# A change to a kernel

A Trainium2 kernel in raw Bass. Each change is traced through the code before it is run; then its result is given, and at the end why.

## The inputs

From the reference program:

~~~python
D_MODEL = 1024
BATCH = 1
SEQ = 1024
DEPTH = 1
CHUNK = 64
EPS = 1e-6
GDN_HEADS = 8
GDN_DK = 64
GDN_DV = 64
CONV_K = 4
GDN_QK = GDN_HEADS * GDN_DK
GDN_V = GDN_HEADS * GDN_DV
GDN_CONV_W = 2 * GDN_QK + GDN_V
FOX_HEADS = 8
FOX_DH = 64
FOX_W = FOX_HEADS * FOX_DH
Q_BLOCK = 128
N_BRANCH = 2
SPLIT_SIZES = (GDN_CONV_W, GDN_V, GDN_HEADS, GDN_HEADS,
               FOX_W, FOX_W, FOX_W, FOX_W, FOX_HEADS,
               N_BRANCH * D_MODEL)
D_IN = sum(SPLIT_SIZES)
kernel_name = "hybrid_gdn_fox_gated_merge"
_drawn_inputs = setup_inputs
def setup_inputs(seed: int = 0) -> dict:
    key = jax.random.key(seed)
    ks = jax.random.split(key, 20)
    f32 = jnp.float32
    nrm = lambda k, shape, scale: jax.random.normal(k, shape, f32) * scale
    gain = lambda k, shape: 1.0 + 0.02 * jax.random.normal(k, shape, f32)
    dt = jnp.exp(jax.random.uniform(ks[5], (DEPTH, GDN_HEADS), f32,
                                    math_log(0.001), math_log(0.1)))
    return {
        'x': jax.random.normal(ks[0], (BATCH, SEQ, D_MODEL), f32),
        'norm_w': gain(ks[1], (DEPTH, D_MODEL)),
        'w_in': nrm(ks[2], (DEPTH, D_MODEL, D_IN), D_MODEL ** -0.5),
        'gate_b': nrm(ks[3], (DEPTH, N_BRANCH * D_MODEL), 0.02),
        'conv_w': nrm(ks[4], (DEPTH, CONV_K, GDN_CONV_W), CONV_K ** -0.5),
        'a_log': jnp.log(jax.random.uniform(ks[6], (DEPTH, GDN_HEADS), f32, 1.0, 16.0)),
        'dt_bias': dt + jnp.log(-jnp.expm1(-dt)),
        'gdn_norm_w': gain(ks[7], (DEPTH, GDN_DV)),
        'f_bias': 2.0 + 0.1 * jax.random.normal(ks[8], (DEPTH, FOX_HEADS), f32),
        'fox_qn_w': gain(ks[9], (DEPTH, FOX_DH)),
        'fox_kn_w': gain(ks[10], (DEPTH, FOX_DH)),
        'fox_on_w': gain(ks[11], (DEPTH, FOX_DH)),
        'w_up_gdn': nrm(ks[12], (DEPTH, GDN_V, D_MODEL), GDN_V ** -0.5),
        'w_up_fox': nrm(ks[13], (DEPTH, FOX_W, D_MODEL), FOX_W ** -0.5),
        'w_out': nrm(ks[14], (DEPTH, D_MODEL, D_MODEL), D_MODEL ** -0.5),
        'final_norm_w': gain(ks[15], (D_MODEL,)),
    }
def setup_inputs(seed=0):
    import zlib
    import numpy as np
    out = dict(_drawn_inputs(seed))
    spreads = {}
    factors = {'norm_w': 3.235,
     'gate_b': 8.0,
     'gdn_norm_w': 8.0,
     'f_bias': 3.153,
     'fox_qn_w': 8.0,
     'fox_kn_w': 8.0,
     'fox_on_w': 8.0,
     'final_norm_w': 2.86}
    for name, (base, spread) in spreads.items():
        noise = np.random.default_rng([zlib.crc32(name.encode()), seed]).standard_normal(out[name].shape)
        drawn = base * np.exp(spread * noise) if base else spread * noise
        out[name] = __import__('jax').numpy.asarray(drawn.astype(out[name].dtype))
    for name, factor in factors.items():
        out[name] = (out[name] * factor).astype(out[name].dtype)
    return out
~~~

## The kernel

This version passes the check below. Parts that the changes do not touch are left out, as marked.

~~~python
import math
from contextlib import ExitStack
import concourse.bass as bass
from concourse import mybir
F32 = mybir.dt.float32
F32R = mybir.dt.float32r
I32 = mybir.dt.int32
ALU = mybir.AluOpType
ACT = mybir.ActivationFunctionType
ds = bass.ds
P = 128
HALF = 512
# ... lines 13 to 18 left out
def program(nc, x, norm_w, w_in, gate_b, conv_w, a_log, dt_bias, gdn_norm_w, f_bias,
            fox_qn_w, fox_kn_w, fox_on_w, w_up_gdn, w_up_fox, w_out, final_norm_w, out):
    _, S, D = x.shape
    H = a_log.shape[1]
    KT = D // P
    NT = S // P
    PAIRS = H // 2
    CONV = conv_w.shape[1]
# ... lines 27 to 34 left out
    QKV_T = QKV // P
# ... lines 36 to 39 left out
    up_view = [w_up_gdn[0].rearrange("(k p) n -> p k n", p=P), w_up_fox[0].rearrange("(k p) n -> p k n", p=P)]
    rows_dram = nc.dram_tensor("rows_scratch", [3, H, S], F32, kind="Internal").ap()
# ... lines 42 to 54 left out
    with ctx:
        def sem(name):
            return ctx.enter_context(nc.semaphore(name))
        def sb(name, shape, dt=F32, where=ctx):
            return where.enter_context(nc.sbuf_tensor(name, shape, dt))
        pj = ctx.enter_context(nc.psum_tensor("pj", [P, 2, HALF], F32))
        pa = ctx.enter_context(nc.psum_tensor("pa", [P, 2, HALF], F32))
        pb = ctx.enter_context(nc.psum_tensor("pb", [P, 2, HALF], F32))
        pc = ctx.enter_context(nc.psum_tensor("pc", [P, 2, HALF], F32))
# ... lines 64 to 85 left out
        def load_w(sp, m, col, slot):
            if not (isinstance(m, int) and m < 2):
                sp.wait_ge(w_ready, m - 1)
            sp.dma_start(w_raw[:, slot], w_view[:, :, ds(col, P)]).then_inc(w_loaded[slot], 16)
        def loads_of(m2, slot):
            return 16 * (m2 + 1) + (16 * (SMALL_DMAS - 1) if slot == 0 else 0)
        def split_hi(act, m, m2, slot):
# ... lines 93 to 95 left out
            nc.scalar.activation(w_hi[:, slot], w_raw[:, slot], ACT.Copy).then_inc(w_hi_done, 1)
# ... lines 97 to 100 left out
        def project(pe, n, slot, half, k, banks=2):
# ... lines 102 to 105 left out
            o = pj[:, half * (banks - 1)]
# ... lines 107 to 216 left out
        TILE_M = [None] + [PAIRS + p for p in range(PAIRS)] + list(range(PAIRS)) + [2 * PAIRS + p for p in range(PAIRS)]
# ... lines 218 to 240 left out
        def half_rows(n):
            return slice(DH * n, DH * n + DH)
# ... lines 243 to 254 left out
        with nc.Block() as block:
            @block.sync
            def _(sp):
# ... lines 258 to 267 left out
                for dst, src in ((gdn_nw[0:DH], gdn_norm_w), (gdn_nw[DH:P], gdn_norm_w),
# ... lines 269 to 273 left out
                    sp.dma_start(dst, src[0].rearrange("(p o) -> p o", o=1)).then_inc(consts_loaded, 16)
# ... lines 275 to 294 left out
                for n, rows in enumerate((crow[32:32 + H], crow[0:H], crow[64:64 + H])):
                    to = rows_dram[n].rearrange("(b a) s -> a b s", b=2) if n < 2 else rows_dram[n]
                    sp.dma_start(to, rows).then_inc(rows_stored, 16)
# ... lines 298 to 301 left out
                for n, src in enumerate((rows_dram[0], rows_dram[1], ln_dram[0])):
# ... lines 303 to 326 left out
                for b in range(2):
                    for p in range(PAIRS):
                        sp.dma_start(at[half_rows(side(b, p)), :, p], ee_heads[b, p]).then_inc(at_loaded, 16)
                sp.wait_ge(er_stored, 16)
                def load_er(t):
# ... lines 332 to 335 left out
                    for b in range(2):
                        sp.dma_start(er_slot(t)[half_rows(b)],
# ... lines 338 to 350 left out
                def load_tt(t):
                    for b in range(2):
                        for c in range(2):
                            sp.dma_start(tinv[half_rows(b), t % 2, c], tt_chunk[b, 2 * t + c]).then_inc(tt_loaded[t % 2], 16)
# ... lines 355 to 362 left out
                for p in range(PAIRS):
                    for b in range(2):
                        row = (N_FOX + p) * P + DH * b
                        sp.dma_start(zg[half_rows(1 - b), p], fox_dram[row:row + DH, :]).then_inc(z_loaded, 16)
# ... lines 367 to 379 left out
            def _(pool):
# ... lines 381 to 396 left out
                def keep_lower(buf, made, keep):
                    for part in range(2):
                        rows = buf[:, 32 * part:32 * part + 32]
# ... lines 400 to 405 left out
            def _(act):
# ... lines 407 to 420 left out
                def high(t):
                    for b in range(2):
                        act.wait_ge(x_turned, 2 * t + b + 1)
                        nc.scalar.activation(h_hi[:, 4 * b:4 * b + 4, P * t:P * t + P],
                                             turn_banks[t % 2][:, b].rearrange("p (k c) -> p k c", c=P), ACT.Copy).then_inc(h_hi_done, 1)
# ... lines 426 to 432 left out
                nc.scalar.activation(w_hi[:, 0, :, 0:ROWS], w_raw[:, 0, :, 0:ROWS], ACT.Copy).then_inc(w_hi_done, 1)
# ... lines 434 to 444 left out
                def take_rows(half):
                    act.wait_ge(pj_done, 2 * half + 1)
                    nc.scalar.activation(u_row[0:ROWS, HALF * half:HALF * half + HALF], (pj, pc)[half][0:ROWS, 0], ACT.Identity,
                                         bias=bias_s[0:ROWS], scale=sgn[0:ROWS]).then_inc(pj_free, 1)
                def take_half(half, psum, count):
                    act.wait_ge(pj_done, count)
                    nc.scalar.activation(xc[:, CONV - 1 + HALF * half:CONV - 1 + HALF * half + HALF],
                                         psum, ACT.Copy).then_inc(pj_free, 1)
                take_rows(0)
                take_half(0, pj[:, 1], 2)
# ... lines 455 to 467 left out
                def take_qkv(n):
                    if n > 1:
                        take_half(1, pj[:, 1], 2 * n + 2)
                        next_hi(n)
                def take_spill(n, half):
# ... lines 473 to 479 left out
                    nc.scalar.activation(stage, pj[:, half], ACT.Copy).then_inc(pj_free, 1)
# ... lines 481 to 483 left out
                def silu_act(n):
# ... lines 485 to 487 left out
                    if n < N_CONV:
                        take_half(0, pj[:, 0], 2 * n + 3)
# ... lines 490 to 495 left out
                def squares(n):
                    act.wait_ge(silu_step, 2 * n)
                    src, dst = (kt, k_sq) if n <= PAIRS else (qt, q_sq)
# ... lines 499 to 504 left out
                    nc.scalar.activation(dst[:, p], src[:, p], ACT.Square).then_inc(sq_done, 1)
# ... lines 506 to 510 left out
                def take_kk(g):
# ... lines 512 to 517 left out
                    nc.scalar.activation(kk_st[:, g % 2].rearrange("p (t b x) -> p b t x", t=2, b=2),
                                         src[:, :, :].rearrange("p b (t x) -> p b t x", t=2), ACT.Copy).then_inc(kk_out, 1)
                def exp_wide(buf, before, done):
                    for part in range(2):
                        act.wait_ge(kept, before + part + 1)
                        rows = buf[:, HALF * 4 * part:HALF * 4 * part + HALF * 4]
# ... lines 524 to 553 left out
                def tile_operands(t):
                    act.wait_ge(k_turned, t + 1)
                    for x in (2 * t, 2 * t + 1):
                        for p in range(PAIRS):
                            last = nc.scalar.activation(ktail[:, x, p], pa[:, p // 2, chunk_cols(2 * (x % 2) + p % 2)], ACT.Copy,
# ... lines 559 to 561 left out
                    for x in (2 * t, 2 * t + 1):
                        for p in range(PAIRS):
                            for b in range(2):
                                last = nc.scalar.activation(vt[half_rows(b), p, chunk_cols(x)],
                                                            pc[half_rows(0), b, chunk_cols(PAIRS * (x % 2) + p)],
                                                            ACT.Copy, scale=tok3[half_rows(0), 2 + b, x, p:p + 1])
# ... lines 568 to 589 left out
                def o_norms(t):
                    o_t, sq_t, rs_t = (buf[:, :, tok_cols(t)] for buf in (qt, vt, kt))
# ... lines 592 to 601 left out
                for t in range(NT):
# ... lines 603 to 613 left out
                    nc.scalar.activation(by_bank(qt[:, :, tok_cols(t)]), o_banks(t)[:, :, 0:2 * P].rearrange("p g (a c) -> p g a c", c=P),
                                         ACT.Copy).then_inc(o_out, 1)
# ... lines 616 to 623 left out
            def _(dve):
# ... lines 625 to 638 left out
                def scaled(t):
# ... lines 640 to 642 left out
                    nc.vector.scalar_tensor_tensor(xs[:, t % 4], xt[:, t], stat[:, t:t + 1], nw_bc,
                                                   ALU.mult, ALU.mult).then_inc(xs_done, 1)
# ... lines 645 to 671 left out
                nc.vector.tensor_tensor(bias_s, bias_raw, sgn, ALU.mult).then_inc(vec_step, 1)
                dve.wait_ge(row_act, 1)
                nc.vector.tensor_scalar(coef, coef, -1.0, None, ALU.mult).then_inc(vec_step, 1)
                nc.vector.tensor_scalar(fox_nw["q"], fox_nw["q"], -(DH ** -0.5), None, ALU.mult).then_inc(vec_step, 1)
# ... lines 676 to 678 left out
                def row_sums():
# ... lines 680 to 682 left out
                    nc.vector.tensor_scalar(sp_row[0:ROWS], sp_row[0:ROWS], coef[0:ROWS], None, ALU.mult).then_inc(row_dve, 1)
                    dve.wait_ge(row_dve, 2)
                    nc.vector.tensor_tensor_scan(crow[0:ROWS], keep_row[0:ROWS], sp_row[0:ROWS], 0.0, ALU.mult, ALU.add).then_inc(row_dve, 1)
                def conv(n):
                    dve.wait_ge(pj_free, 2 * n + 4)
                    y = qkv[:, TILE_M[n]]
                    for d in range(CONV):
                        col = (CONV - 1 - d) * QKV_T + TILE_M[n]
                        tap = cst[:, col:col + 1]
                        src = xc[:, CONV - 1 - d:CONV - 1 - d + S]
                        if d == 0:
                            nc.vector.tensor_scalar(y, src, tap, None, ALU.mult).then_inc(conv_step, 1)
                        else:
                            dve.wait_ge(conv_step, CONV * (n - 1) + d)
                            nc.vector.scalar_tensor_tensor(y, src, tap, y, ALU.mult, ALU.add).then_inc(conv_step, 1)
# ... lines 698 to 709 left out
                    nc.vector.tensor_tensor(y, y, ebuf[:, :], ALU.mult).then_inc(silu_step, 1)
                done = [0]
                def substitute(count):
                    for _ in range(count):
# ... lines 714 to 719 left out
                        nc.vector.tensor_tensor(part, tm[:, j:j + 1, j + 1:C].broadcast_to([P, j, w]),
                                                tm[:, 0:j, j:j + 1].broadcast_to([P, j, w]), ALU.mult).then_inc(m_step, 1)
# ... lines 722 to 724 left out
                def spread(buf, part, left, right, done):
                    js = slice(32 * part, 32 * part + 32)
                    nc.vector.tensor_tensor(buf[:, js], left.unsqueeze(1).broadcast_to([P, 32, C]),
                                            right[:, js].unsqueeze(2).broadcast_to([P, 32, C]), ALU.subtract).then_inc(done, 1)
                for n in range(1, N_CONV + 1):
                    conv(n)
                    if n == 7:
# ... lines 732 to 734 left out
                        nc.vector.scalar_tensor_tensor(rr[:, 0], mq[:, 2], -0.5, mq[:, 1], ALU.mult, ALU.add).then_inc(r_done, 1)
                        nc.vector.scalar_tensor_tensor(rr[:, 1], mq[:, 2], 0.5, mq[:, 0], ALU.mult, ALU.add).then_inc(r_done, 1)
                        dve.wait_ge(r_done, 1)
                        nc.vector.tensor_tensor(rr[:, 0], rr[:, 0], mq[:, 0], ALU.add).then_inc(r_done, 1)
                    if n == 8:
                        dve.wait_ge(tokq_done, 4)
                        nc.vector.tensor_scalar(glr[:, 0], glr[:, 0], glv[:, :], None, ALU.mult).then_inc(tokq_done, 1)
# ... lines 742 to 746 left out
                    if n == 11:
                        dve.wait_ge(mq_loaded, 64)
                        nc.vector.scalar_tensor_tensor(rr[:, 2], mq[:, 3], -0.5, mq[:, 0], ALU.mult, ALU.add).then_inc(r_done, 1)
# ... lines 750 to 753 left out
                nc.vector.scalar_tensor_tensor(tm, tm, -1.0, dk, ALU.mult, ALU.mult).then_inc(m_step, 1)
                def tile_scores(t):
# ... lines 756 to 758 left out
                    nc.vector.tensor_tensor(scores, pb[:, :, 0:PAIRS * C].rearrange("p g (x i) -> p g x i", x=2), scores,
                                            ALU.mult).then_inc(at_done, 1)
                def scale_q(t):
                    dve.wait_ge(er_loaded[t % 2], 32 * (t // 2) + 32)
                    dve.wait_ge(kq_mm, t + 1)
                    nc.vector.tensor_tensor(qt[:, :, tok_cols(t)], qt[:, :, tok_cols(t)], er_slot(t),
                                            ALU.mult).then_inc(qg_done, 1)
# ... lines 766 to 788 left out
                def chunk(t, c):
# ... lines 790 to 793 left out
                    nc.vector.tensor_tensor(s_dec, now, gl[:, x].unsqueeze(2).broadcast_to([P, PAIRS, DH]),
                                            ALU.mult).then_inc(s_decay, 1)
# ... lines 796 to 798 left out
                    nc.vector.tensor_tensor(from_keys, pb[:, 0, 0:PAIRS * DH].rearrange("p (a d) -> p a d", d=DH),
                                            tok3[:, 0, x].unsqueeze(2).broadcast_to([P, PAIRS, DH]),
                                            ALU.mult).then_inc(r_step, 1)
# ... lines 802 to 814 left out
                def z_gate(p):
                    dve.wait_ge(zexp_done, 3 * p + 3)
                    nc.vector.scalar_tensor_tensor(zg[:, p], zg[:, p], gdn_nw, ebuf[:, :], ALU.mult,
                                                   ALU.mult).then_inc(zg_step, 1)
                def o_scale(t):
                    o_t = qt[:, :, tok_cols(t)]
                    dve.wait_ge(ors_done, 2 * t + 2)
                    nc.vector.tensor_tensor(o_t, o_t, kt[:, :, tok_cols(t)], ALU.mult).then_inc(o_normed, 1)
                def o_gate(first, last):
# ... lines 824 to 826 left out
                    nc.vector.tensor_tensor(zg[:, :, cols], qt[:, :, cols], zg[:, :, cols], ALU.mult)
# ... lines 828 to 850 left out
            def _(pe):
# ... lines 852 to 861 left out
                def project_half(n, half):
# ... lines 863 to 866 left out
                    o = (pj, pc)[half][used, n]
# ... lines 868 to 909 left out
                def key_products(o, t, col):
                    for p in range(PAIRS):
                        for b in range(2):
                            for c in range(2):
                                cols = chunk_cols(2 * t + c)
                                last = nc.tensor.matmul(o[half_rows(c), b, col + C * p:col + C * p + C],
                                                        kt[half_rows(b), p, cols], kt[half_rows(b), p, cols],
# ... lines 917 to 924 left out
                for n in range(2, N_CONV + 1):
# ... lines 926 to 933 left out
                    if n == 11:
# ... lines 935 to 937 left out
                        for b in range(2):
                            nc.tensor.matmul(pc[half_rows(b), 0, 0:C], tokq[:, 0], perm[:, b], start=True, stop=True)
                            nc.tensor.matmul(pc[half_rows(0), 0, chunk_cols(2 + b)], tokq[:, 2], perm[:, b],
                                             start=True, stop=True)
                            for p in range(0, PAIRS, 2):
                                nc.tensor.matmul(pc[half_rows(side(b, p)), 0, C:2 * C].rearrange("p (n a) -> p n a", a=PAIRS)[:, :, p:p + 2],
# ... lines 944 to 949 left out
                for n in range(N_Z, N_G):
                    project_tile(n)
                    if KQ_AT <= n < KQ_AT + NT:
# ... lines 953 to 957 left out
                        for x in (2 * t, 2 * t + 1):
                            for p in (0, 2, 1, 3):
                                for b in range(2):
                                    last = nc.tensor.matmul(pb[half_rows(side(b, p)), p // 2, chunk_cols(2 * (x % 2) + p % 2)],
                                                            kt[half_rows(b), p, chunk_cols(x)], qt[half_rows(b), p, chunk_cols(x)],
                                                            start=True, stop=True)
                        last.then_inc(kq_mm, 1)
                        for x in (2 * t, 2 * t + 1):
                            for p in (0, 2, 1, 3):
                                for b in range(2):
                                    last = nc.tensor.matmul(pa[half_rows(side(b, p)), p // 2, chunk_cols(2 * (x % 2) + p % 2)],
                                                            kt[half_rows(b), p, chunk_cols(x)], ident[half_rows(b), half_rows(b)],
                                                            start=True, stop=True)
                        last.then_inc(k_turned, 1)
                        for x in (2 * t, 2 * t + 1):
                            for p in range(PAIRS):
                                for b in range(2):
                                    last = nc.tensor.transpose(pc[half_rows(0), b, chunk_cols(PAIRS * (x % 2) + p)],
                                                               vt[half_rows(b), p, chunk_cols(x)], ident[half_rows(b), half_rows(b)])
# ... lines 977 to 983 left out
                def from_state(t, c):
# ... lines 985 to 996 left out
                    for p in range(PAIRS):
                        for b in range(2):
                            keys = nc.tensor.matmul(pb[half_rows(b), 0, chunk_cols(p)], kt[half_rows(b), p, cols],
                                                    now[half_rows(b), p], start=True, stop=True)
                            queries = nc.tensor.matmul(o_banks(t)[half_rows(1 - b), p // 2, chunk_cols(2 * (p % 2) + c)],
                                                       now[half_rows(b), p], qt[half_rows(b), p, cols],
# ... lines 1003 to 1005 left out
                def through(t, c):
# ... lines 1007 to 1009 left out
                    for p in (0, 2, 1, 3):
                        for b in range(2):
                            last = nc.tensor.matmul(pb[half_rows(side(b, p)), p // 2, U_COL + DH * (p % 2):U_COL + DH * (p % 2) + DH],
                                                    tinv[half_rows(b), t % 2, c, p],
                                                    vt[half_rows(b), p, chunk_cols(x)], start=True, stop=True)
                    last.then_inc(u_mm, 1)
                def from_values(t, c):
# ... lines 1017 to 1020 left out
                    for p in range(PAIRS):
                        for b in range(2):
                            rows = half_rows(side(b, p))
                            states = nc.tensor.matmul(pb[half_rows(b), p // 2, S_COL + DH * (p % 2):S_COL + DH * (p % 2) + DH],
                                                      ktail[rows, x, p], vt[rows, p, cols],
                                                      start=True, stop=True)
                            outs = nc.tensor.matmul(o_banks(t)[half_rows(1 - b), p // 2, chunk_cols(2 * (p % 2) + c)], vt[rows, p, cols],
# ... lines 1028 to 1061 left out
        mst = sb("mst", [P, HALF], where=st)
        gate = sb("gate", [P, HALF], where=st)
# ... lines 1064 to 1072 left out
        up_hi = sb("up_hi", [P, 2, PAIRS, P], F32R, where=st)
        up_lo = sb("up_lo", [P, 2, PAIRS, P], F32R, where=st)
        ya_hi = sb("ya_hi", [P, PAIRS, S], F32R, where=st)
        ya_lo = sb("ya_lo", [P, PAIRS, S], F32R, where=st)
        up_raw = sb("up_raw", [P, PAIRS, P], where=st)
        mpart = sb("mpart", [P, 2], where=st)
        onesr = sb("onesr", [P, 1], F32R, where=st)
        ngb = sb("ngb", [P, 2 * KT], where=st)
        with ExitStack() as own:
# ... lines 1082 to 1087 stand in the diff
        total = [[fa[:, 4 + n, HALF * b:HALF * b + HALF] for b in range(2)] for n in range(2)]
        merged = fa
        rbc, rbc_k = rv[:, 0], rv[:, 1]
        gate_b1, mst_b1 = fa[:, 5, 0:HALF], fa[:, 6, 0:HALF]
# ... lines 1092 to 1097 left out
        yb_hi, yb_lo = ya_hi, ya_lo
        score_banks = ((pa[:, 0], pb[:, 0]), (pa[:, 1], pc[:, 0]))
        pv_bank = pc[:, 1]
# ... lines 1101 to 1103 left out
        banks = (pj, pa, pb, pc)
# ... lines 1105 to 1109 left out
        const_made = sem("const_made")
        ya_hi_done = sem("ya_hi_done")
        ya_ready = sem("ya_ready")
        up_loaded = sem("up_loaded")
        up_hi_done = sem("up_hi_done")
        up_ready = sem("up_ready")
        up_done = sem("up_done")
        up_free = sem("up_free")
# ... lines 1118 to 1120 left out
        m_stored = sem("m_stored")
# ... lines 1122 to 1154 left out
        ma_loaded = [sem("ma_loaded0"), sem("ma_loaded1")]
# ... lines 1156 to 1195 left out
        def low_step(g):
            s = (g + 2) % PER
            return g + 2 + (5 - s if 2 <= s <= 4 and 0 <= g < STEPS - 2 else 0)
        def tiles_split(g):
# ... lines 1200 to 1205 stand in the diff
            return slice(DH * hh, DH * hh + DH)
        def slot(v):
            return (0, v) if v < 4 else (1, v - 4)
        def max_unit(i):
# ... lines 1210 to 1230 left out
        with nc.Block() as block:
            @block.sync
            def _(sp):
                def load_raw(tile):
                    sp.wait_ge(w_ready, N3 + tile)
# ... lines 1236 to 1247 stand in the diff
                def load_qk(p):
                    if p:
                        sp.wait_ge(qk_lo, 2 * p)
                    load_fox(fq, 0, p, q_loaded)
# ... lines 1252 to 1270 left out
                    sp.dma_start(y_dram[P * p:P * p + P, half_cols(h)], u_buf[:, half_cols(h)]).then_inc(y_stored[h], 16)
                def load_v(p):
                    if p:
                        sp.wait_ge(fsum_mm, p + 1)
# ... lines 1275 to 1282 stand in the diff
                load_fox(fz, 3, 0, fz_loaded)
                load_up(2)
                for g in range(STEPS + TAIL):
                    p, s = divmod(g, PER)
                    v = s - 1
# ... lines 1288 to 1301 left out
                    for t in ups_split(g - 1):
                        load_up(t + 3)
# ... lines 1304 to 1314 left out
                def load_ma(tile):
                    sp.dma_start(ma[:, tile % 2], m_dram[P * tile:P * tile + P, :]).then_inc(ma_loaded[tile % 2], 16)
# ... lines 1317 to 1321 left out
                for i in range(KT):
                    if KT + 3 + i < GATE_TILES:
                        load_raw(KT + 3 + i)
                        load_up(KT + 3 + i)
# ... lines 1326 to 1347 left out
            def _(pool):
                nc.gpsimd.memset(mst[:, 0:P], 0.0).then_inc(const_made, 1)
                pool.wait_ge(const_made, 1)
                nc.gpsimd.affine_select(mst[:, 0:P], mst[:, 0:P], pattern=[[-1, P]], base=0, channel_multiplier=1,
                                        compare_op=ALU.is_ge, fill=-NEG).then_inc(const_made, 1)
# ... lines 1353 to 1360 left out
            def _(act):
                def squares(p, n, src, loaded):
                    act.wait_ge(loaded, 16 * p + 16)
                    if p:
                        act.wait_ge(f_normed, 2 * p)
                        act.wait_ge(z_step, 2 * p)
                        dst = (rbc, fv)[n]
                    else:
                        dst = fa[:, 2 + n]
                    nc.scalar.activation(dst, src, ACT.Square).then_inc(fsq_done, 1)
# ... lines 1371 to 1376 left out
                def high_part(p, n):
                    for hh in range(2):
                        if p:
                            act.wait_ge(score_mm[hh], SLOTS * p)
                    dst, src = ((q_hi, fq), (k_hi, fk))[n]
                    act.wait_ge(f_normed, 2 * p + n + 1)
                    nc.scalar.activation(dst, src, ACT.Copy).then_inc(qk_hi, 1)
                def split_w_hi(tile):
                    slot = (N3 + tile) % 2
                    act.wait_ge(w_loaded[0], RAW0 + 16 * tile)
# ... lines 1387 to 1396 stand in the diff
                def sigmoid(v, buf):
                    act.wait_ge(gate_plus, v + 1)
                    nc.scalar.activation(buf, buf, ACT.Ln).then_inc(gate_act, 1)
                    act.wait_ge(gate_act, 2 * v + 1)
                    nc.scalar.activation(buf, buf, ACT.Exp, scale=-1.0).then_inc(gate_act, 1)
                def exp_a(v):
                    act.wait_ge(up_free, 1 if v == 2 else v)
                    gate_exp(v, pj[:, 0], gate[:, :])
                def store_m(v):
                    act.wait_ge(up_free, v + 1)
                    act.dma_start(m_dram[P * (v // 2):P * (v // 2) + P, half_cols(v % 2)],
                                  mst_b1 if v == 1 else mst[:, :]).then_inc(m_stored, 16)
                def weights(p, v):
# ... lines 1410 to 1418 left out
                    for hh in range(2):
                        dst = weight[v % 2][hh] if j else total[h][hh]
                        col = NT * (2 * p + hh) + j
                        act.wait_ge(score_mm[hh], SLOTS * p + v + 1)
                        nc.scalar.activation(dst[:, cols], bank(u, hh)[:, cols], ACT.Exp, bias=ccol[:, col:col + 1],
                                             scale=-1.0).then_inc(p_exp[hh], 1)
                def take_out(p, h):
# ... lines 1426 to 1431 left out
                    nc.scalar.activation(u_buf[:, half_cols(h)], pv_bank, ACT.Copy).then_inc(usq_done, 1)
                    if n:
                        act.wait_ge(ss_mm, n)
                    nc.scalar.activation(usq[:, :], pv_bank, ACT.Square).then_inc(usq_done, 1)
# ... lines 1436 to 1445 left out
                def values_out(p, h):
# ... lines 1447 to 1449 left out
                    nc.scalar.activation(v_tok[:, 4 * h:4 * h + 4], side_bank.rearrange("p (t d) -> p t d", d=P),
                                         ACT.Copy).then_inc(v_out, 1)
                def ya_high(k):
                    nc.scalar.activation(ya_hi[:, k], zg[:, k], ACT.Copy).then_inc(ya_hi_done, 1)
                squares(0, 0, fq, q_loaded)
                squares(0, 1, fv, k_loaded)
                split_w_hi(1)
                act.wait_ge(ngb_done, 2)
                exp_a(0)
# ... lines 1459 to 1467 stand in the diff
                    nc.scalar.activation(mask_swap[head_rows(hh), :], mst[head_rows(1 - hh), 0:P], ACT.Copy)
                nc.scalar.activation(maskr[:, :], mst[:, 0:P], ACT.Copy).then_inc(const_made, 2)
# ... lines 1470 to 1480 stand in the diff
                for g in range(STEPS + TAIL):
                    p, s = divmod(g, PER)
                    v = s - 1
                    if g < STEPS and s:
                        weights(p, v)
                        if v == SLOTS - 1 and p + 1 < PAIRS:
                            high_part(p + 1, 0)
                            high_part(p + 1, 1)
# ... lines 1489 to 1498 left out
                    for u in gates_through(g - 1):
                        if u >= 2:
                            sigmoid(u, gate[:, :])
# ... lines 1502 to 1528 left out
                    for t in ups_through(g - 1):
                        split_up_hi(t + 2)
# ... lines 1531 to 1534 left out
                def out_high(k):
                    act.wait_ge(wo_loaded[k % 2], 16 * (k // 2 + 1))
                    nc.scalar.activation(ohl[:, k, 0], wo_raw[:, k % 2], ACT.Copy).then_inc(o_hi_done, 1)
                def exp_b(v):
                    if v - 2 * KT >= 4:
                        act.wait_ge(up2_read, v - 2 * KT - 3)
                    gate_exp(v, pj[:, v % 2], gates[:, v % 4])
                for i in range(KT + 1):
# ... lines 1543 to 1545 left out
                    if i == 0:
                        act.wait_ge(up_done, 2 * KT)
                        for k in range(PAIRS):
# ... lines 1549 to 1552 left out
                            nc.scalar.activation(yb_hi[:, k], yb_raw[k], ACT.Copy).then_inc(yb_hi_done, 1)
                    if i < KT:
                        for h in range(2):
                            sigmoid(2 * KT + 2 * i + h, gates[:, (2 * i + h) % 4])
                    if KT + i + 2 < GATE_TILES:
                        split_w_hi(KT + i + 2)
                    if i and KT + i + 1 < GATE_TILES:
                        split_up_hi(KT + i + 1)
                    if i in (2, 3):
                        if i == 2:
# ... lines 1563 to 1566 left out
                            act.wait_ge(up_free, 2 * KT)
                        out_high(i - 2)
                act.wait_ge(pj_done, 2 * N3 + 4 * KT)
                for k in range(KT):
                    act.wait_ge(up2_read, 2 * k + 2)
                    nc.scalar.activation(m_hi[:, k], merged[:, k], ACT.Copy).then_inc(m_hi_done, 1)
# ... lines 1573 to 1604 left out
            def _(dve):
                nc.vector.tensor_scalar(ngb[:, :], cst[:, 64:64 + 2 * KT], -1.0, None, ALU.mult).then_inc(ngb_done, 1)
                nc.vector.memset(ones[:, :], 1.0).then_inc(ngb_done, 1)
                nc.vector.memset(mcol[:, :], 0.0).then_inc(ngb_done, 1)
                nc.vector.scalar_tensor_tensor(pick[:, :], ident[:, 0:4], -1.0, ident[:, DH:DH + 4], ALU.mult,
                                               ALU.subtract).then_inc(ngb_done, 1)
                def normalise(p, n):
                    t, name, loaded = ((fq, "q", rq_loaded), (fk, "k", rk_loaded))[n]
                    rows = rbc_k if p == 0 and n else rbc
                    dve.wait_ge(loaded, 32 * p + 32)
                    dve.wait_ge(fsq_done, 2 * p + n + 1)
                    nc.vector.scalar_tensor_tensor(t, fv if p == 0 and n else t, fox_nw[name], rows, ALU.mult,
                                                   ALU.mult).then_inc(f_normed, 1)
                def low_part(p, n):
                    dst, src, hi = ((q_lo, fq, q_hi), (k_lo, fk, k_hi))[n]
                    for hh in range(2):
                        if p:
                            dve.wait_ge(score_mm[hh], SLOTS * p)
                    dve.wait_ge(qk_hi, 2 * p + n + 1)
                    nc.vector.tensor_tensor(dst, src, hi.bitcast(F32), ALU.subtract).then_inc(qk_lo, 1)
                def split_w_lo(tile):
                    slot = (N3 + tile) % 2
                    dve.wait_ge(w_hi_done, N3 + tile + 1)
                    nc.vector.tensor_tensor(w_lo[:, slot], w_raw[:, 0], w_hi[:, slot].bitcast(F32),
# ... lines 1629 to 1635 stand in the diff
                    nc.vector.tensor_scalar(buf, buf, LN_MAX, 1.0, ALU.min, ALU.add).then_inc(gate_plus, 1)
# ... lines 1637 to 1645 stand in the diff
                    first = b < 4 or i % 2 == 0
                    last = b < 4 or i % 2 == 1
                    for hh in range(2):
                        if i == 0:
# ... lines 1650 to 1652 left out
                            else:
                                dve.wait_ge(ngb_done, 3)
                                dve.wait_ge(const_made, 5)
# ... lines 1656 to 1669 left out
                def spread_max(p, h):
# ... lines 1671 to 1677 left out
                    nc.vector.tensor_tensor(lift[:, :].rearrange("p (b c) -> p b c", c=P),
                                            side_bank[:, 0:P].unsqueeze(1).broadcast_to([P, 4, P]),
                                            pick[:, :].unsqueeze(2).broadcast_to([P, 4, P]), ALU.mult).then_inc(r_made, 1)
# ... lines 1681 to 1695 left out
                def out_gate(p, h):
# ... lines 1697 to 1699 left out
                    nc.vector.tensor_tensor(u_buf[:, cols], u_buf[:, cols], fz[:, cols], ALU.mult).then_inc(u_step, 1)
                def out_y(p, h):
# ... lines 1702 to 1705 left out
                    nc.vector.tensor_tensor(u_buf[:, cols], u_buf[:, cols], fac[:, :], ALU.mult).then_inc(yb_done, 1)
                split_w_lo(1)
                plus(0, gate[:, :])
                for k in range(PAIRS):
                    dve.wait_ge(ya_hi_done, k + 1)
# ... lines 1711 to 1721 stand in the diff
                            plus(u, gate[:, :])
                    for t in tiles_split(g):
                        split_w_lo(t + 2)
                    for t in ups_split(g):
                        split_up_lo(t + 2)
                    for u in units_through(g - 1):
                        if u >= 2:
                            gated(u, gate[:, :], mst[:, :])
                for g in range(STEPS + TAIL):
# ... lines 1731 to 1734 left out
                    if g >= STEPS:
                        if g == STEPS + 1:
                            out_gate(PAIRS - 1, 1)
                            add_squares(2 * PAIRS - 1)
                        if g == STEPS + 3:
# ... lines 1740 to 1747 stand in the diff
                        row_max(p, 3)
                        spread_max(p, 0)
                        gate_steps(g)
                    elif v < 4:
# ... lines 1752 to 1762 left out
                        if v == 3:
                            spread_max(p, 1)
                            dve.wait_ge(z_act, 3 * p + 3)
                            nc.vector.scalar_tensor_tensor(fz, fz, fox_nw["o"], fv, ALU.mult, ALU.mult).then_inc(z_step, 1)
                            if p:
                                out_y(p - 1, 1)
                    else:
# ... lines 1770 to 1773 left out
                        if v == 8:
                            if p + 1 < PAIRS:
                                normalise(p + 1, 0)
                            add_squares(2 * p)
                            out_gate(p, 0)
                        if v == 10:
                            if p + 1 < PAIRS:
                                normalise(p + 1, 1)
# ... lines 1782 to 1789 left out
                    nc.vector.tensor_tensor(m_lo[:, k], merged[:, k], m_hi[:, k].bitcast(F32),
                                            ALU.subtract).then_inc(m_ready, 1)
                def merge(v):
                    i, h = divmod(v, 2)
                    dve.wait_ge(gate_act, 2 * (2 * KT + v) + 2)
# ... lines 1795 to 1801 stand in the diff
                    if i == 0:
                        for k in range(PAIRS):
                            dve.wait_ge(yb_hi_done, k + 1)
                            nc.vector.tensor_tensor(yb_lo[:, k], yb_raw[k], yb_hi[:, k].bitcast(F32),
                                                    ALU.subtract).then_inc(yb_ready, 1)
# ... lines 1807 to 1817 left out
                    if i and KT + i + 1 < GATE_TILES:
                        split_up_lo(KT + i + 1)
# ... lines 1820 to 1825 left out
                for t in range(NT):
# ... lines 1827 to 1837 left out
                    for half in range(2):
                        dve.wait_ge(sum_done, 4 * t + half + 1)
                        nc.vector.tensor_tensor(y[:, half_cols(half)], xo[:, s, half_cols(half)], fn_bc[:, half_cols(half)],
                                                ALU.mult).then_inc(sum_done, 1)
                    dve.wait_ge(fsq2_done, 5 * t + 5)
                    for half in range(2):
                        dve.wait_ge(sum_done, 4 * t + half + 3)
                        nc.vector.tensor_scalar(y[:, half_cols(half)], y[:, half_cols(half)], fstat[:, s, 1:2], None,
                                                ALU.mult).then_inc(final_done, 1)
            @block.tensor
            def _(pe):
                done = [0]
                def gate_product(v, k):
                    tile, half = divmod(v, 2)
                    n = N3 + tile
                    if k == 0:
# ... lines 1854 to 1861 left out
                        else:
                            pe.wait_ge(pj_free, 2 * N3 + v + 1)
                            if v == 2 * KT + 1:
                                pe.wait_ge(up_free, 2 * KT)
                    o = pj[:, half if v == 1 or v >= 2 * KT else 0]
# ... lines 1867 to 1872 left out
                def up_product(v, k, o, y_hi, y_lo):
                    tile, half = divmod(v, 2)
                    if k == 0 and half == 0:
                        pe.wait_ge(up_ready, tile + 1)
                    cols = half_cols(half)
                    nc.tensor.matmul(o, up_hi[:, tile % 2, k], y_hi[:, k, cols], start=(k == 0), stop=False)
                    nc.tensor.matmul(o, up_hi[:, tile % 2, k], y_lo[:, k, cols], start=False, stop=False)
                    last = nc.tensor.matmul(o, up_lo[:, tile % 2, k], y_hi[:, k, cols], start=False, stop=(k == PAIRS - 1))
                    if k == PAIRS - 1:
                        last.then_inc(up_done, 1)
                def fill(count):
                    for _ in range(count):
# ... lines 1885 to 1888 left out
                            gate_product(2 * KT + v, k)
                            continue
                        v, k = divmod(f, UNIT)
                        if k < KT:
# ... lines 1893 to 1899 stand in the diff
                    if p:
                        pe.wait_ge(r_made, 2 * p)
                    src = (rbc, fv) if p else (fa[:, 2], fa[:, 3])
                    for n in range(4):
# ... lines 1904 to 1916 left out
                def max_scores(p, i):
# ... lines 1918 to 1922 left out
                    if p == 0 and i == 0:
                        pe.wait_ge(const_made, 5)
# ... lines 1925 to 1942 left out
                def key_scores(p, v):
# ... lines 1944 to 1951 left out
                    for m, (q_part, k_part) in enumerate(((q_hi, k_hi), (q_hi, k_lo), (q_lo, k_hi))):
# ... lines 1953 to 1969 left out
                            if part:
                                last.then_inc(score_mm[hh], 1)
                def values(p, v):
                    h, j = slot(v)
# ... lines 1974 to 1979 stand in the diff
                        pe.wait_ge(p_exp[hh], SLOTS * p + v + 1)
                    for hh in range(2):
                        src = weight[v % 2][hh] if j else total[h][hh]
                        last = nc.tensor.matmul(pv_bank[head_rows(hh), cols], v_tok[:, j, head_rows(hh)], src[:, cols],
# ... lines 1984 to 2006 left out
                def turn_values(p, h):
                    if h == 0:
# ... lines 2009 to 2011 left out
                        else:
                            pe.wait_ge(const_made, 6)
# ... lines 2014 to 2023 left out
                for k in range(KT):
                    gate_product(2, k)
                pe.wait_ge(c_rows, 16)
                pe.wait_ge(frow_act, 1)
# ... lines 2028 to 2038 stand in the diff
                        values(p - 1, SLOTS - 2)
                        values(p - 1, SLOTS - 1)
                        weight_sums(p - 1, 1)
                    max_scores(p, 0)
# ... lines 2043 to 2088 left out
                def up_b(i):
                    for h in range(2):
# ... lines 2091 to 2093 left out
                        if v >= 6:
                            pe.wait_ge(up_free, 2 * KT + v - 5)
                        for k in range(PAIRS):
                            up_product(2 * KT + v, k, up_banks[v % 6], yb_hi, yb_lo)
# ... lines 2098 to 2112 left out
                for k in range(KT):
                    pe.wait_ge(m_ready, k + 1)
                    pe.wait_ge(o_ready, k + 1)
                    for t in BANK_ORDER if k < KT - 1 else range(4):
                        if k == 0:
                            if t == 0:
                                pe.wait_ge(pj_free, 2 + 2 * N3 + 4 * KT)
                            else:
                                pe.wait_ge(up_free, 2 * KT + (14, 16, 12)[t - 1])
# ... lines 2122 to 2147 left out
~~~

## The check

Each version is built for the chip and then run in the instruction-level simulator with its race detector on. The run must end, and the outputs must be finite and agree with the reference within bounds. A version can fail by a data race, a semaphore race, a deadlock, NaN or inf, wrong values, a read of memory that it has not written, or a refusal by the build. The simulator fills memory that was never written with NaN and refuses most reads of bytes that still belong to an earlier tile.

## Change 1, to the kernel above

~~~diff
--- before.py
+++ after.py
@@ -1082,6 +1082,8 @@
             qk = sb("qk", [P, 4, S], F32R, where=own)
         ma = sb("ma", [P, 2, S], where=st)
         gates = sb("gates", [P, 4, HALF], where=st)
+        up_side = ma[:, 0, 0:PAIRS * P].rearrange("p (k n) -> p k n", n=P)
+        SIDE = 32
         pick, ones = vecs[:, 10:14], vecs[:, 14:15]
         c_all, u_buf, fz = fa[:, 0:2], fa[:, 6], fa[:, 7]
         weight = [[fa[:, 2 + n, HALF * b:HALF * b + HALF] for b in range(2)] for n in range(2)]
@@ -1200,6 +1202,8 @@
             return [t for t in range(KT) if low_step(step_of(t * 2 * UNIT + UNIT + KT - 1)) == g]
         def ups_split(g):
             return [t for t in range(KT) if low_step(step_of(t * 2 * UNIT + 2 * UNIT - 1)) == g]
+        def up_source(tile):
+            return up_side if tile == 1 else up_raw[:, :, :]
         def half_cols(h):
             return slice(HALF * h, HALF * h + HALF)
         def head_rows(hh):
@@ -1236,12 +1240,14 @@
                     col = COL_GATE + tile * P
                     sp.dma_start(w_raw[:, 0], w_view[:, :, col:col + P]).then_inc(w_loaded[0], 16)
                 def load_up(tile):
-                    if tile:
+                    if tile > 1:
                         sp.wait_ge(up_ready, tile)
                     col = (tile % KT) * P
                     for b in range(2):
                         to = half_rows(1 - b if tile < KT else b)
-                        sp.dma_start(up_raw[to], up_view[tile // KT][half_rows(b), :, col:col + P]).then_inc(up_loaded, 16)
+                        sp.dma_start((up_side if tile == 1 else up_raw)[to],
+                                     up_view[tile // KT][half_rows(b), :, col:col + P]).then_inc(
+                                         ma_loaded[0] if tile == 1 else up_loaded, 16)
                 def load_fox(dst, part, p, loaded):
                     row = (part * PAIRS + p) * P
                     sp.dma_start(dst, fox_dram[row:row + P, :]).then_inc(loaded, 16)
@@ -1275,8 +1281,8 @@
                     load_fox(fv, 2, p, v_loaded)
                 sp.dma_start(mst[0:H * NT, P:2 * P], rows_dram[2].rearrange("h (j p) -> (h j) p", p=P)).then_inc(c_rows, 16)
                 load_up(0)
+                load_up(1)
                 norm_rows(0)
-                load_up(1)
                 load_raw(2)
                 sp.wait_ge(f_normed, 2)
                 load_v(0)
@@ -1387,10 +1393,13 @@
                     act.wait_ge(pj_done, 2 * (N3 + tile - 1))
                     nc.scalar.activation(w_hi[:, slot], w_raw[:, 0], ACT.Copy).then_inc(w_hi_done, 1)
                 def split_up_hi(tile):
-                    act.wait_ge(up_loaded, 32 * tile + 32)
+                    if tile == 1:
+                        act.wait_ge(ma_loaded[0], SIDE)
+                    else:
+                        act.wait_ge(up_loaded, 32 * max(tile, 1))
                     if tile >= 2:
                         act.wait_ge(up_done, 2 * (tile - 1))
-                    nc.scalar.activation(up_hi[:, tile % 2], up_raw[:, :, :], ACT.Copy).then_inc(up_hi_done, 1)
+                    nc.scalar.activation(up_hi[:, tile % 2], up_source(tile), ACT.Copy).then_inc(up_hi_done, 1)
                 def gate_exp(v, psum, dst):
                     act.wait_ge(pj_done, 2 * N3 + v + 1)
                     nc.scalar.activation(dst, psum, ACT.Exp, bias=ngb[:, v // 2:v // 2 + 1], scale=-1.0).then_inc(pj_free, 1)
@@ -1459,9 +1468,11 @@
                 row_norms(0)
                 for k in range(PAIRS):
                     ya_high(k)
+                sigmoid(0, gate[:, :])
                 act.wait_ge(ya_ready, PAIRS)
                 split_up_hi(0)
                 gate_exp(1, pj[:, 1], gate_b1)
+                split_up_hi(1)
                 act.wait_ge(const_made, 2)
                 for hh in range(2):
                     nc.scalar.activation(identr[head_rows(hh), :], ident[head_rows(hh), head_rows(hh)], ACT.Copy)
@@ -1470,11 +1481,9 @@
                 nc.scalar.activation(onesr[:, :], ones[:, :], ACT.Copy).then_inc(const_made, 1)
                 act.wait_ge(c_turned, 1)
                 nc.scalar.activation(ccol[:, 0:H * NT], side_bank[:, 0:H * NT], ACT.Copy, scale=-1.0).then_inc(const_made, 1)
-                sigmoid(0, gate[:, :])
                 high_part(0, 0)
+                high_part(0, 1)
                 sigmoid(1, gate_b1)
-                split_up_hi(1)
-                high_part(0, 1)
                 store_m(0)
                 exp_a(2)
                 store_m(1)
@@ -1629,7 +1638,7 @@
                                             ALU.subtract).then_inc(w_ready, 1)
                 def split_up_lo(tile):
                     dve.wait_ge(up_hi_done, tile + 1)
-                    nc.vector.tensor_tensor(up_lo[:, tile % 2], up_raw[:, :, :], up_hi[:, tile % 2].bitcast(F32),
+                    nc.vector.tensor_tensor(up_lo[:, tile % 2], up_source(tile), up_hi[:, tile % 2].bitcast(F32),
                                             ALU.subtract).then_inc(up_ready, 1)
                 def plus(v, buf):
                     dve.wait_ge(pj_free, 2 * N3 + v + 3)
@@ -1637,9 +1646,11 @@
                 def gated(v, buf, dst):
                     dve.wait_ge(gate_act, 2 * v + 2)
                     dve.wait_ge(up_done, v + 1)
+                    if v == 0:
+                        dve.wait_ge(const_made, 6)
                     if v != 1:
                         dve.wait_ge(m_stored, 16 * v)
-                    nc.vector.tensor_tensor(dst, pj[:, 1], buf, ALU.mult).then_inc(up_free, 1)
+                    nc.vector.tensor_tensor(dst, pv_bank if v == 1 else pj[:, 1], buf, ALU.mult).then_inc(up_free, 1)
                 def row_max(p, i):
                     b, cols = max_piece(i)
                     u = max_unit(i)
@@ -1711,11 +1722,11 @@
                     nc.vector.tensor_tensor(ya_lo[:, k], zg[:, k], ya_hi[:, k].bitcast(F32), ALU.subtract).then_inc(ya_ready, 1)
                 split_up_lo(0)
                 plus(1, gate_b1)
+                split_up_lo(1)
                 normalise(0, 0)
+                normalise(0, 1)
                 gated(0, gate[:, :], mst[:, :])
-                normalise(0, 1)
-                split_up_lo(1)
-                gated(1, gate_b1, mst_b1)
+                low_part(0, 0)
                 def gate_steps(g):
                     for u in gates_through(g - 1):
                         if u >= 2:
@@ -1740,8 +1751,11 @@
                             out_y(PAIRS - 1, 1)
                         gate_steps(g)
                     elif s == 0:
-                        low_part(p, 0)
+                        if p:
+                            low_part(p, 0)
                         row_max(p, 0)
+                        if p == 0:
+                            gated(1, gate_b1, mst_b1)
                         row_max(p, 1)
                         low_part(p, 1)
                         row_max(p, 2)
@@ -1795,7 +1809,7 @@
                     dve.wait_ge(up_done, 2 * KT + v + 1)
                     nc.vector.tensor_tensor(gates[:, v % 4], up_banks[v % 6], gates[:, v % 4], ALU.mult).then_inc(up_free, 1)
                     dve.wait_ge(up_free, 2 * KT + v + 1)
-                    dve.wait_ge(ma_loaded[i % 2], 16 * (i // 2) + 16)
+                    dve.wait_ge(ma_loaded[i % 2], (SIDE if i % 2 == 0 else 0) + 16 * (i // 2) + 16)
                     nc.vector.tensor_tensor(merged[:, i, half_cols(h)], ma[:, i % 2, half_cols(h)], gates[:, v % 4],
                                             ALU.add).then_inc(up2_read, 1)
                 for i in range(KT + 1):
@@ -1893,7 +1907,7 @@
                             gate_product(v, k)
                             continue
                         if k == KT:
-                            pe.wait_ge(up_free, v)
+                            pe.wait_ge(up_free, v if v > 2 else 1)
                         up_product(v, k - KT, pj[:, 1], ya_hi, ya_lo)
                 def head_sums(p):
                     pe.wait_ge(fsq_done, 2 * p + 2)
@@ -1974,6 +1988,8 @@
                     cols = span_of(v)
                     if v == 0:
                         pe.wait_ge(v_out, 2 * p + 2)
+                        if p == 0:
+                            pe.wait_ge(up_free, 2)
                     if j == 0 and 2 * p + h:
                         pe.wait_ge(usq_done, 2 * (2 * p + h))
                     for hh in range(2):
@@ -2028,11 +2044,9 @@
                 nc.tensor.transpose(side_bank[:, 0:H * NT], mst[0:H * NT, P:2 * P], ident[0:H * NT, 0:H * NT]).then_inc(c_turned, 1)
                 pe.wait_ge(ya_ready, PAIRS)
                 pe.wait_ge(pj_free, 2 * N3 + 4)
-                for k in range(PAIRS):
-                    up_product(0, k, pj[:, 1], ya_hi, ya_lo)
-                pe.wait_ge(up_free, 1)
-                for k in range(PAIRS):
-                    up_product(1, k, pj[:, 1], ya_hi, ya_lo)
+                for v, bank_of in enumerate((pj[:, 1], pv_bank)):
+                    for k in range(PAIRS):
+                        up_product(v, k, bank_of, ya_hi, ya_lo)
                 done[0] = AHEAD
                 for p in range(PAIRS):
                     if p:
~~~

### Trace

1. Hunks in order.
 - Names: `up_side` over `ma[:, 0, 0:512]`, `SIDE = 32`, `up_source(tile)`.
 - SP `load_up`: tile 1 goes to `up_side`, counts on `ma_loaded[0]`, and does not wait. `load_up(1)` moves before `norm_rows(0)`.
 - ACT `split_up_hi`: new wait counts and source. ACT order: `sigmoid(0)` and `split_up_hi(1)` earlier, `high_part(0, 1)` before `sigmoid(1)`.
 - DVE `split_up_lo` source; `gated` gets a `const_made` wait and reads `pv_bank` for v = 1. DVE order: `split_up_lo(1)` and `normalise(0, 1)` earlier, `low_part(0, 0)` before the loop, `gated(1)` after `row_max(0, 0)`.
 - `merge`: `ma_loaded` count raised for even i.
 - PE: `fill` wait for v = 2, `values` waits `up_free` 2, `up_product(1)` goes to `pv_bank` with no wait before it.

2. Where does `ma` live? `qk` ([P, 4, S], 16 KiB per partition) is opened in `own`, which closes before `ma` (8 KiB) and `gates` (8 KiB) are allocated. Those two fill the same bytes. So `up_side` overlaps 2 KiB of one of q_hi, q_lo, k_hi, k_lo. The unpacking of `qk` is left out, so all four parts are tested.

3. Can a part be written while tile 1 is still being read?
 - The reads are `split_up_hi(1)` on ACT and `split_up_lo(1)` on DVE.
 - The first write of any part is `high_part(0, 0)`, after `act.wait_ge(f_normed, 1)`. That increment belongs to `normalise(0, 0)`, which DVE issues after `split_up_lo(1)`. The ACT read is earlier on ACT itself.
 - The Trainium skill's VectorE page gives strict FIFO and a pipeline drain between operations. Its warning concerns a read following a write, whereas this is a read followed by a later write.
 - `split_up_lo(1)` also waits `up_hi_done` 2, so ACT's read completes before `normalise(0, 0)` is reached. `low_part(0, 0)` waits `qk_hi` 1, later still. All four parts are ordered.

4. Is `up_side` fully landed before its read? The two DMAs cover `half_rows(1)` and `half_rows(0)`, 64 partitions each by [4, 128]; each adds 16, and ACT waits `SIDE` = 32. DVE follows through `up_hi_done` 2. The DMA starts in the second Block, before any printed use of `qk`. The end of the first Block is left out. The `up_side` reads are fp32 SBUF starting at partition 0, legal for ACT and DVE.

5. Counts on `up_loaded`: tile 0 brings it to 32 and the wait is 32*max(0,1) = 32. Tile 2 brings it to 64 and the wait is 64; tile 9 brings it to 288 and the wait is 288. `load_up(2)` waits `up_ready` 2, so tile 0 has left `up_raw`; tile t waits `up_ready` t, hence tile t-1 was split. No two tiles are in flight on one count.

6. Counts on `ma_loaded[0]`: 32 after the side load, then 48, 64, 80, 96 for tiles 0, 2, 4, 6. `merge` waits 32+16*(i//2)+16: i = 0 gives 48, i = 2 gives 64, i = 6 gives 96. Odd i keeps 16, 32 and so on, on the other semaphore. Could `load_ma(0)` fill ACT's wait for 32? It is issued on SP after `load_up(2)`, whose wait on `up_ready` 2 follows that read. Closed.

7. `mst` in `gated(0)`. It overwrites `mst[:, 0:P]`, read by the mask copies, and `mst[:, P:2P]`, read by the transpose. Formerly `sigmoid(0)` stood after the `ccol` copy and carried that order. Now `dve.wait_ge(const_made, 6)` does: the pool adds 2, `maskr` adds 2, `onesr` 1, `ccol` 1. The last follows `c_turned`, so PE has read the rows. The wait is restored.

8. Gate buffers.
 - `sigmoid(0)` waits `gate_plus` 1, from `plus(0)`, which DVE issues before the `ya_lo` loop and which needs only `exp_a(0)`.
 - `exp_a(2)` rewrites `gate` after `up_free` 1.
 - `gate_b1` is `fa[:, 5, 0:HALF]`, the bytes of `total[1][0]`, and is now read later. ACT writes `total[1]` in `weights(0, 4)`, but `store_m(1)` before the loop holds ACT until `up_free` 2, so `gated(1)` has read it.
 - `mst_b1` is in `u_buf`. `gated(2)` still waits `m_stored` 32. `take_out` has left-out waits, but `exp_a(3)` on ACT waits `up_free` 3, which carries the store.

9. PSUM. Unit 0 is in `pj[:, 1]`, unit 1 in `pc[:, 1]`.
 - `pe.wait_ge(pj_free, 2 * N3 + 4)` frees `pj[:, 1]` from gate unit 1.
 - `pv_bank` has no printed earlier use in this block. Score banks are pa 0, pb 0, pa 1, pc 0; `side_bank` is defined in left-out lines, but `spread_max` names it, while `take_out` names `pv_bank`.
 - Unit 2 goes back to `pj[:, 1]` after `up_free` 1, when `gated(0)` has read it. Unit 3 waits `up_free` 3, unit 4 waits 4.
 - `values(0, 0)` is the next write of `pv_bank`; it waits `up_free` 2, signalled by `gated(1)`. No collision on either bank. Each product starts with `start=(k == 0)` in its own bank.

10. Is there a cycle?
 - SP: `load_up(0)`, `load_up(1)` without waits, `norm_rows(0)`, `load_raw(2)`, then `f_normed` 2.
 - ACT: `sigmoid(0)`, `ya_ready`, `split_up_hi(0)`, `gate_exp(1)`, `split_up_hi(1)`, constants, `c_turned`. PE gives `c_turned` after gate unit 2 and `frow_act` 1, which `row_norms(0)` supplies earlier.
 - DVE: `split_up_lo(0)`, `plus(1)` (needs `gate_exp(1)`), `split_up_lo(1)`, both `normalise`, `gated(0)` (needs `const_made` 6, `up_done` 1), `low_part(0, 0)` (needs `qk_hi` 1). ACT reaches `high_part(0, 0)` with `f_normed` 1 already given.
 - ACT then needs `f_normed` 2, `gate_plus` 2, `up_free` 1: all earlier on DVE.

11. The loop's new knot: `store_m(1)` waits `up_free` 2, from `gated(1)`, which now stands behind `row_max(0, 0)` and so behind PE's `max_scores(0, 0)`. Does PE need ACT's loop first? For p = 0 the PE body starts with `max_scores(p, 0)`; the printed wait is `const_made` 5, given before. Its q and k parts come from `high_part` calls that precede `store_m(1)`. `gated(1)` needs `gate_act` 4 from `sigmoid(1)`, also before it, and `up_done` 2, which PE gives before the loop. Any `fill` here meets unit 2 with `up_free` 1, or gate units that `exp_a(2)` frees before `store_m(1)`. No cycle.

12. `low_part(0, 0)` runs once: before the loop, and `if p:` skips it at p = 0. `qk_lo` keeps its order 1, 2. `normalise(0, 1)` reads `fv`, and `load_v(0)` waits `f_normed` 2, so moving it earlier is harmless.

13. No fault was found. The riskiest access is the tile-1 load into bytes shared with `qk`; it closes on `split_up_lo(1)` standing before `normalise(0, 0)`, whose `f_normed` releases `high_part(0, 0)`. What remains is left-out use of `pc[:, 1]` or of `qk` bytes. The forecast is a pass.

Verdict before the run: it passes the check (chance of passing: 84 in 100).

### Result

The version passed the check. It also gave the right result on a Trainium2 chip.

## Why change 1 passed

A near version failed with a data race:

~~~text
RaceCondition: Single-core race (core 0)
WRITE(mst) without proper synchronization with prior op READ(mst) which is Activation instruction #500, but this WRITE is only synchronized with Activation instructions through #495.
Prior Instruction I-5475 : ACT Activation out=[dt.float32r@maskr_set:[[128, 128], [1, 128]]] in=[dt.float32@mst_set:[[512, 128], [1, 128]], 0, 1, 0] func=ActivationFunctionType.Copy  update:S[const_made]+=2
Current Instruction I-6504 : DVE TensorTensor wait:S[m_stored]>=0 out=[dt.float32@mst_set:[[512, 128], [1, 512]]] in=[dt.float32@pj_set+512:[[1024, 128], [1, 512]], dt.float32@gate_set:[[512, 128], [1, 512]]] op=AluOpType.mult  update:S[up_free]++1
~~~

From that version to this one:

~~~diff
--- before.py
+++ after.py
@@ -1647,4 +1647,6 @@
                     dve.wait_ge(gate_act, 2 * v + 2)
                     dve.wait_ge(up_done, v + 1)
+                    if v == 0:
+                        dve.wait_ge(const_made, 6)
                     if v != 1:
                         dve.wait_ge(m_stored, 16 * v)
~~~

On DVE `gated(0)` now stands later in the queue, after `split_up_lo(1)` and `normalise(0, 1)`, but the `gate_act` 2 that it waits for is given earlier on ACT. Its output is `mst[:, :]`, which covers `mst[:, 0:P]`. ACT still reads those columns for `mask_swap` and `maskr`, and PE's transpose reads columns P to 2P.

Before the change, `sigmoid(0, gate[:, :])` stood after the `ccol` copy on ACT, so the wait for `gate_act` 2 also ordered those reads. The change moves `sigmoid(0)` ahead of them, and the order of ACT's reads goes with it.

The near version shows this. DVE I-6504 writes `mst` while the `maskr` copy, ACT #500, is unordered, and its knowledge of ACT ends at #495. That is likely `split_up_hi(1)`, learned through `up_hi_done` 2: four `identr` and `mask_swap` copies stand between the two.

The only wait added is `dve.wait_ge(const_made, 6)` for v = 0. The printed increments are pool 2, `maskr` 2, `onesr` 1 and `ccol` 1. The `ccol` copy follows `act.wait_ge(c_turned, 1)`, so PE's read is covered too.

The rule comes from the message: a write must be synchronized with the earlier read on the other engine. The Trainium skill's overview likewise says that engines synchronize only through semaphores. The chip run gave the right result for this version; the near version on a chip is not run.

The trace in hindsight. The forecast was right. Step 7 decided it: it named the order once carried by `sigmoid(0)` and the wait that restores it, and its sum 2+2+1+1 = 6 recounts.
Step 3 says the "VectorE page gives strict FIFO"; that page gives the DRAIN, while strict FIFO for these queues is stated on the TensorE and PSUM pages. The ordering found there stands, through `up_hi_done` 2 and `f_normed` 1.
Steps 2, 9, 10 and 11 leaned on left-out lines: the `qk` unpacking, the place of `side_bank`, the body of `row_norms` and the waits in `max_scores`. The pass settles, for the simulator, that no race or deadlock arose there. The chip's right result is separate evidence.

To carry over. When an instruction whose semaphore another engine waits on is moved earlier in its queue, list the reads it used to follow, and check that the overwriting instruction still waits for the last of them.
